# A change to a kernel

A Trainium2 kernel in Tile. Each change is traced through the code before it is run; then its result is given, and at the end why.

## The inputs

From the reference program:

~~~python
D_MODEL = 2048
BATCH = 1
SEQ = 256
DEPTH = 2
D_MIX = D_MODEL
HEAD_DIM = 64
ATTN_WIDTH = D_MIX // 2
N_Q_HEADS = ATTN_WIDTH // HEAD_DIM
N_KV_HEADS = max(1, N_Q_HEADS // 8)
KV_WIDTH = N_KV_HEADS * HEAD_DIM
WINDOW = 128
ATTN_BLOCK = 128
SSM_WIDTH = D_MIX // 4
SSM_GROUP = 16
SSM_GROUPS = SSM_WIDTH // SSM_GROUP
SSM_STATE = 64
DT_MIN = 1e-3
DT_MAX = 1e-1
GMLP_WIDTH = D_MIX - ATTN_WIDTH - SSM_WIDTH
GMLP_CHUNK = 128
GMLP_HEAD = 128
GMLP_GROUPS = GMLP_WIDTH // GMLP_HEAD
D_IN_PROJ = ATTN_WIDTH + 2 * KV_WIDTH + SSM_WIDTH + 2 * GMLP_WIDTH
D_FF = -(-8 * D_MODEL // (3 * 256)) * 256
EPS = 1e-5
kernel_name = "hybrid_parallel_heads_s5_gmlp_swa"
_first_inputs = setup_inputs
_narrow_inputs = setup_inputs
~~~

The reference program's inputs, by name, type and shape:

~~~text
x: float32 [1, 256, 2048]
norm_mix: float32 [2, 2048]
w_in: float32 [2, 2048, 2816]
attn_sinks: float32 [2, 16]
ssm_lam_re: float32 [2, 32, 64]
ssm_lam_im: float32 [2, 32, 64]
ssm_log_dt: float32 [2, 32]
ssm_b_re: float32 [2, 32, 64, 16]
ssm_b_im: float32 [2, 32, 64, 16]
ssm_c_re: float32 [2, 32, 16, 64]
ssm_c_im: float32 [2, 32, 16, 64]
ssm_d: float32 [2, 512]
ssm_w_glu: float32 [2, 512, 512]
gmlp_ln_g: float32 [2, 512]
gmlp_ln_b: float32 [2, 512]
gmlp_w_s: float32 [2, 4, 128, 128]
gmlp_b_s: float32 [2, 4, 128]
out_norm_attn: float32 [2, 1024]
out_norm_ssm: float32 [2, 512]
out_norm_gmlp: float32 [2, 512]
w_out: float32 [2, 2048, 2048]
norm_ffn: float32 [2, 2048]
w_gate: float32 [2, 2048, 5632]
w_up: float32 [2, 2048, 5632]
w_down: float32 [2, 5632, 2048]
norm_final: float32 [2048]
~~~

## The kernel

This version passes the check below. Parts that the changes do not touch are left out, as marked.

~~~python
import contextlib
import math
import numpy as np
import concourse.bass as bass
import concourse.tile as tile
from concourse import bacc, mybir
from concourse.bass_utils import run_bass_kernel_spmd
F32 = mybir.dt.float32
F32R = mybir.dt.float32r
AF = mybir.ActivationFunctionType
ALU = mybir.AluOpType
L = 2
D = 2048
KD = D // 128
DFF = 5632
NFF = DFF // 512
NIN = 2816
EPS = 1e-5
NEG = -3.0e38
MAGIC = 12582912.0
TWO_PI = 2.0 * math.pi
C1 = 6.28125
C2 = float((np.array([TWO_PI - C1], np.float32).view(np.uint32) & np.uint32(0xFFFFF000)).view(np.float32)[0])
C3 = float(np.float32(TWO_PI - C1 - C2))
SIN_SCALE = TWO_PI * (1.0 - 4e-7)
PERM = np.array([4 * (p % 32) + p // 32 for p in range(128)])
FF_SETS = [[0, 1, 2, 3], [4, 5, 6, 7], [8, 9, 10]]
C_K, C_V, C_U, C_ZU, C_ZV = 1024, 1152, 1280, 1792, 2304
def out_tiles():
    order = [(0, 0), (0, 1), (1, 0), (1, 1), None, (0, 3), (1, 3), (0, 2), (1, 2)]
    order += [(2, k) for k in (0, 1, 3, 2)] + [(3, k) for k in (0, 1, 3, 2)]
    return order
def down_parts(s):
    n = len(s)
    if n > 3:
        return [(c, range(n)) for c in range(4)]
    return [(0, range(n - 1)), (1, range(n - 1)), (0, [n - 1]), (1, [n - 1]), (2, range(n)), (3, range(n))]
def stream_plan():
    plan = []
    for l in range(L):
        for c in (0, C_K, 512, C_U, C_ZV, C_ZU):
            w = 256 if c == C_K else 512
            plan += [("w_in", l, k, c, w) for k in range(w // 128)]
        for t in out_tiles():
            plan += [("ssm_w_glu", l, 0, 0, 512)] if t is None else [("w_out", l, t[1], 512 * t[0], 512)]
        for s in FF_SETS:
            for c in s:
                plan += [("w_gate", l, k, 512 * c, 512) for k in range(4)]
                plan += [("w_up", l, k, 512 * c, 512) for k in range(4)]
            for n, part in down_parts(s):
                plan += [("w_down", l, s[i], 512 * n, 512) for i in part]
    return plan
def pack_weights(arrs):
    plan = stream_plan()
    out = np.empty((len(plan), 2, 128, 1024), np.float32)
    for i, (name, l, k, c, w) in enumerate(plan):
        kt = 2048 // w
        blk = arrs[name][l][k * kt * 128:(k + 1) * kt * 128, c:c + w]
        out[i] = blk.reshape(2, kt // 2, 128, w).transpose(0, 2, 1, 3).reshape(2, 128, 1024)
    return out.reshape(-1, 128, 1024)
def cols(a):
    return np.ascontiguousarray(a.reshape(a.shape[0], -1, 128).transpose(2, 0, 1))
def layout(arrs):
    f = np.float32
# ... lines 65 to 88 left out
    def state(a):
        return a.reshape(L, 16, 2, 64).transpose(2, 3, 0, 1).reshape(128, L * 16)
    ldt = np.broadcast_to(arrs["ssm_log_dt"][:, :, None], (L, 32, 64))
    m["prm"] = np.ascontiguousarray(
        np.stack([state(arrs["ssm_lam_re"]), state(arrs["ssm_lam_im"]), state(ldt)], 1))
    def pairs(a):
        return a.reshape(L, 16, 2, 64, 16).transpose(2, 3, 0, 1, 4).reshape(128, L, 4, 4, 16)
    bc = [pairs(arrs["ssm_b_re"]), pairs(arrs["ssm_b_im"]),
          pairs(arrs["ssm_c_re"].swapaxes(2, 3)), pairs(arrs["ssm_c_im"].swapaxes(2, 3))]
    m["bc"] = np.ascontiguousarray(
        np.stack(bc, 0).transpose(2, 3, 1, 0, 4, 5).reshape(L, 4, 128, 256))
    return m
class Split:
    def __init__(self, parts):
        self.parts = parts
    def _at(self, i, k0, k1):
        hi, lo, base = self.parts[k0 // 8 if len(self.parts) > 1 else 0]
        return (hi, lo)[i][:, k0 - base:k1 - base]
    def hi(self, k0, k1):
        return self._at(0, k0, k1)
    def lo(self, k0, k1):
        return self._at(1, k0, k1)
class Homes:
    TAGS = (
        (),
        ('whi', 'wlo'),
        ('xh', 'xl', 'ya', 'yb'),
        ('stash', 'S', 'U4', 'st', 'wst', 'v', 'bb'),
    )
    def __init__(self, pools):
        self.home = {t: p for ts, p in zip(self.TAGS, pools) for t in ts}
        self.rest = pools[0]
    def tile(self, shape, dtype, tag, name, bufs=1):
        return self.home.get(tag, self.rest).tile(shape, dtype, tag=tag, name=name, bufs=bufs)
class Builder:
    def __init__(self, nc, tc, pools, dr):
        self.nc, self.tc, self.dr = nc, tc, dr
        self.const, self.work, self.ps, self.dram = pools
        self.tasks = []
        self.prep_busy = False
        self.used = {}
        self.plan = stream_plan()
    NRAW, NH = 5, 4
    FINE = 3
    LEAD_HI, LEAD_LO = 3, 2
    def stream_init(self):
        self.raw, self.hi, self.lo = {}, {}, {}
        self.n_dma = self.n_hi = self.n_lo = self.cur = 0
        self.total = 2 * len(self.plan)
    def pump(self, most=99):
        nc = self.nc
        while most > 0 and self.n_dma < self.total and self.n_dma < self.n_lo + self.NRAW:
            most -= 1
            j = self.n_dma
            t = self.work.tile([128, 1024], F32, tag="raw", name="raw", bufs=self.NRAW)
            nc.sync.dma_start(out=t, in_=self.dr["wts"][j])
            self.raw[j] = t
            self.n_dma += 1
    def split_hi(self):
        j = self.n_hi
        h = self.work.tile([128, 1024], F32R, tag="whi", name="whi", bufs=self.NH)
        w = 512 if j < self.FINE else 1024
        for o in range(0, 1024, w):
            self.nc.scalar.activation(out=h[:, o:o + w], in_=self.raw[j][:, o:o + w], func=AF.Copy)
        self.hi[j] = h
        self.n_hi += 1
    def split_lo(self):
        j = self.n_lo
        o = self.work.tile([128, 1024], F32R, tag="wlo", name="wlo", bufs=self.NH)
        r = self.raw.pop(j)
        w = 512 if j < self.FINE else 1024
        for i in range(0, 1024, w):
            self.nc.vector.tensor_tensor(out=o[:, i:i + w], in0=r[:, i:i + w], in1=self.hi[j][:, i:i + w], op=ALU.subtract)
        self.lo[j] = o
        self.n_lo += 1
        self.pump()
    def take_half(self):
# ... lines 166 to 168 left out
        self.pump()
        while True:
            a = self.n_hi < self.total and self.n_hi <= i + min(self.LEAD_HI, 1 + i // 2) and self.n_hi < self.n_dma
            if a:
                self.split_hi()
            b = self.n_lo < self.n_hi and self.n_lo <= i + min(self.LEAD_LO, i // 2)
            if b:
                self.split_lo()
            if not (a or b):
                break
        self.cur += 1
        return self.hi[i], self.lo[i]
    def spawn(self, gen, delay=0):
        t = {"g": gen, "w": delay, "done": False}
        self.tasks.append(t)
        return t
    def _step(self, t):
        try:
            w = next(t["g"])
            t["w"] = w if w else 0
        except StopIteration:
            t["done"] = True
            self.tasks.remove(t)
    def tick(self, cap=6):
        n = 0
        for t in list(self.tasks):
            if t["done"]:
                continue
            if t["w"] > 0:
                t["w"] -= 1
            elif n < cap:
                self._step(t)
                n += 1
    def need(self, *ts):
        for t in ts:
            while not t["done"]:
                self.stalls = getattr(self, "stalls", 0) + 1
                self.tick()
    def acc(self):
        return [self.ps.tile([128, 512], F32, tag="acc", name="acc", bufs=4) for _ in range(2)]
    LIMITS = {"side": 4, "sc": 2, "pT": 2, "t4": 4}
    def grab(self, tag):
        while self.used.get(tag, 0) >= self.LIMITS[tag]:
            yield 0
        self.used[tag] = self.used.get(tag, 0) + 1
        if tag == "side":
            return self.ps.tile([128, 512], F32, tag="side", name="side", bufs=4)
        w = {"t4": 1024, "sc": 516}.get(tag, 512)
        return self.work.tile([128, w], F32, tag=tag, name=tag, bufs=self.LIMITS[tag])
    def take(self, tag, n):
        while self.used.get(tag, 0) >= n:
            yield 0
        self.used[tag] = self.used.get(tag, 0) + 1
    def drop(self, tag):
        self.used[tag] -= 1
    def unit(self, acc, xs, k, wh, wl, n, first, last, ms=(0, 1)):
        nc = self.nc
        xh, xl = xs.hi(k, k + 1), xs.lo(k, k + 1)
        for m in ms:
            o = acc[m][:, 0:n]
            a, b = xh[:, 0, 128 * m:128 * m + 128], xl[:, 0, 128 * m:128 * m + 128]
            nc.tensor.matmul(out=o, lhsT=a, rhs=wh, start=first, stop=False)
            nc.tensor.matmul(out=o, lhsT=a, rhs=wl, start=False, stop=False)
            nc.tensor.matmul(out=o, lhsT=b, rhs=wh, start=False, stop=last)
    def dense(self, acc, xs, ks, n=512, first=True, last=True, ready=None):
        per = 1024 // n
        wh = wl = None
        for i, k in enumerate(ks):
            if ready is not None:
                self.need(ready[k])
            if i % per == 0:
                wh, wl = self.take_half()
            o = n * (i % per)
            self.unit(acc, xs, k, wh[:, o:o + n], wl[:, o:o + n], n,
                      first and i == 0, last and i == len(ks) - 1)
            if n == 512 or i % 2:
                self.tick()
    def dense_tail(self, acc, xs, ks):
        ks = list(ks)
        self.dense(acc, xs, ks[:-8], last=False)
        halves = [self.take_half() for _ in range(4)]
        for m in range(2):
            for i, k in enumerate(ks[-8:]):
                wh, wl = halves[i // 2]
                o = 512 * (i % 2)
                self.unit(acc, xs, k, wh[:, o:o + 512], wl[:, o:o + 512], 512, False, i == 7, ms=(m,))
    @staticmethod
    def events():
        return [{"done": False} for _ in range(8)]
    def rstd_from(self, out, ss, scale):
        nc = self.nc
        w = out.shape[-1]
        t = self.work.tile([128, 2], F32, tag="ms", name="ms", bufs=4)[:, 0:w]
        nc.vector.tensor_scalar(out=t, in0=ss, scalar1=scale, scalar2=EPS, op0=ALU.mult, op1=ALU.add)
        nc.gpsimd.tensor_tensor(out=out, in0=t, in1=self.nh[:, 0:w], op=ALU.pow)
    def new_x_norm(self):
        ss = self.work.tile([128, 2, 4], F32, tag="ss", name="ss", bufs=2)
        rs = self.work.tile([128, 2], F32, tag="rs", name="rs", bufs=2)
        return {"ss": ss, "rs": rs, "n": 0, "tasks": {}}
    def x_stats(self, nrm, n):
        nc = self.nc
        junk = yield from self.grab("t4")
        for m in range(2):
            nc.scalar.activation(out=junk[:, 512 * m:512 * m + 512], in_=self.x[:, m, 512 * n:512 * n + 512], func=AF.Square,
                                 accum_out=nrm["ss"][:, m, n:n + 1])
        self.drop("t4")
        nrm["n"] += 1
        if nrm["n"] == 4:
            t = self.work.tile([128, 2], F32, tag="ms", name="ms", bufs=4)
            nc.vector.tensor_reduce(out=t, in_=nrm["ss"], op=ALU.add, axis=mybir.AxisListType.X)
            self.rstd_from(nrm["rs"], t, 1.0 / D)
# ... lines 280 to 294 left out
    def turn_T(self, src, dst, ev, k0, gain):
        nc = self.nc
        yield from self.take("st", 2)
        t = self.work.tile([128, 1024], F32, tag="st", name="turn", bufs=2)
# ... lines 299 to 302 left out
        d = self.dram.tile([4, 32, 4, 256], F32, tag="turned", name="turned", bufs=4)
# ... lines 304 to 310 left out
        q = self.work.tile([128, 1024], F32, tag="qT", name="quad", bufs=2)
# ... lines 312 to 315 left out
        for c in range(0, 8, step):
# ... lines 317 to 319 left out
            if gain is None:
                nc.scalar.activation(out=h, in_=qv[:, c:c + step], func=AF.Copy)
                nc.vector.tensor_tensor(out=o, in0=qv[:, c:c + step], in1=h.bitcast(F32), op=ALU.subtract)
            else:
                g = gain[:, k:k + 1]
                nc.scalar.activation(out=h, in_=qv[:, c:c + step], func=AF.Copy, scale=g)
# ... lines 326 to 328 left out
            if c % 4 == 4 - step:
                ev[(k0 + c // 2) // 2]["done"] = True
        self.drop("qT")
    def x_chunk_turned(self, nrm, ev, n, gofs, l, pre):
        pre()
        yield 0
        yield from self.turn_T(lambda m: self.x[:, m, 512 * n:512 * n + 512], self.X, ev, 4 * n,
                               self.gains[:, l, gofs:gofs + 16])
        yield from self.x_stats(nrm, n)
    def x_chunk(self, nrm, ev, n, gofs, l, pre=None):
        if pre is not None:
            pre()
            yield 8
        yield from self.to_T(lambda k, m: self.x[:, m, 512 * n + 128 * k:512 * n + 128 * k + 128],
                             self.X, ev, 4 * n, 2, self.gains[:, l, gofs:gofs + 16])
        if l == 0 and gofs == 0:
            yield 5 - n
        yield from self.x_stats(nrm, n)
    def evac_T(self, ps, dst, k0, gain):
        nc = self.nc
        if gain is None:
            o = dst.hi(k0, k0 + 2).rearrange("p a b -> p (a b)")
            q = dst.lo(k0, k0 + 2).rearrange("p a b -> p (a b)")
            nc.scalar.activation(out=o, in_=ps, func=AF.Copy)
            nc.vector.tensor_tensor(out=q, in0=ps, in1=o, op=ALU.subtract)
            return
        for i in range(2):
            for kk in range(2):
# ... lines 357 to 359 left out
                if i == 0:
                    nc.scalar.activation(out=h, in_=src, func=AF.Copy, scale=gain[:, k:k + 1])
                else:
                    nc.vector.scalar_tensor_tensor(out=o, in0=src, scalar=gain[:, k:k + 1],
                                                   in1=h.bitcast(F32), op0=ALU.mult, op1=ALU.subtract)
    def small(self, name):
        return self.const.tile([128, 32], F32, name=name, tag=name)
    def reduce_turns(self, dst, src, tmp, mul):
        nc = self.nc
        nc.vector.tensor_scalar(out=tmp, in0=src, scalar1=mul, scalar2=MAGIC, op0=ALU.mult, op1=ALU.add)
        nc.vector.tensor_scalar(out=tmp, in0=tmp, scalar1=MAGIC, scalar2=None, op0=ALU.subtract)
        nc.vector.scalar_tensor_tensor(out=dst, in0=src, scalar=mul, in1=tmp, op0=ALU.mult, op1=ALU.subtract)
    def ssm_small(self):
# ... lines 373 to 378 left out
        TT = lambda o, a, b, op: v.tensor_tensor(out=o, in0=a, in1=b, op=op)
# ... lines 380 to 399 left out
        P = [128, 32, 5]
        self.pfr, self.pfi, self.pfn = [self.const.tile(P, F32, name=n, tag=n) for n in ("pfr", "pfi", "pfn")]
        self.per, self.pei = [self.const.tile([128, 32, 4], F32, name=n, tag=n) for n in ("per", "pei")]
        self.cre, self.cim, self.rho4, self.phh, self.phl = [self.small(n) for n in ("cre", "cim", "rho4", "phh", "phl")]
        A = [(self.pfr[:, :, d], self.pfi[:, :, d]) for d in range(5)]
# ... lines 405 to 444 left out
        hr = self.work.tile([128, 32], F32R, tag="smh", name="smh", bufs=1)
# ... lines 446 to 449 left out
        yield 0
    def ssm_store(self, ct):
        if ct in (0, 3):
            t = self.work.tile([128, 3584], F32, tag="stash", name="stash", bufs=1)
            S = self.work.tile([128, 512], F32, tag="S", name="S", bufs=1)
        else:
            t = self.work.tile([128, 4096], F32, tag=("ya", "yb")[ct - 1], name="stashb", bufs=1)
            S = t[:, 3584:4096]
        st = {"all": t[:, 0:3584], "cs": t[:, 2816:3328], "S": S.rearrange("p (o a b) -> p o a b", o=2, b=64)}
        o = 0
        for nm, w in (("wr", 512), ("wi", 512), ("m", 512), ("gr", 640), ("gn", 640), ("cos", 256), ("sin", 256), ("d0", 256)):
            st[nm] = t[:, o:o + w]
            o += w
        return st
    def ssm_load(self, l, ct):
        st = self.stash[(l, ct)] = self.ssm_store(ct)
        save, turns = self.saved[l][ct]
        for o in range(2):
            self.nc.sync.dma_start(out=st["all"][:, 512 * o:512 * o + 512],
                                   in_=turns[o].rearrange("c (q g) s -> q c (g s)", q=4))
        self.nc.sync.dma_start(out=st["all"][:, 1024:3584], in_=save)
        yield 2
    def load_bc(self):
        if not self.bc_order:
            return
        self.bc = self.work.tile([128, 4, 4, 16], F32, tag="bc", name="bc", bufs=1)
        self.nc.sync.dma_start(out=self.bc.rearrange("p a b c -> p (a b c)"), in_=self.dr["bc"][self.bc_order.pop(0)])
    def ssm_prep(self, l, ct, save=None):
        nc = self.nc
        v, pool = nc.vector, nc.gpsimd
        s0 = 16 * l + 4 * ct
        while self.prep_busy or not self.small_done:
            yield 0
        self.prep_busy = True
        st = self.stash[(l, ct)] = self.ssm_store(ct if save is None else 0 if l else 2)
        bc = self.bc
        slow = 12 if l else 0
        geng = pool if l else v
        c3 = lambda t, n: t[:, s0:s0 + 4].unsqueeze(2).to_broadcast([128, 4, n])
        v3 = lambda t: t.rearrange("p (a b) -> p a b", b=64)
        it = self.iota.unsqueeze(1).to_broadcast([128, 4, 64])
        cs = st["cs"]
        def cmul(eng, out, t, ar, pr, ai, pi, op, nq):
            sh = [128, 4, nq, 16]
            t, o = [z[:, 0:64 * nq].rearrange("p (a q b) -> p a q b", q=nq, b=16) for z in (t, out)]
            e = lambda a: a.unsqueeze(2).to_broadcast(sh)
            f = lambda p: p[:, s0:s0 + 4].unsqueeze(3).to_broadcast(sh)
            eng.tensor_tensor(out=t, in0=e(ai), in1=f(pi), op=ALU.mult)
            eng.tensor_tensor(out=o, in0=e(ar), in1=f(pr), op=ALU.mult)
            eng.tensor_tensor(out=o, in0=o, in1=t, op=op)
        def spread(out, src, n):
            o = out.rearrange("p (a b) -> p a b", b=32)
            i = src[:, 0:16 * n].rearrange("p (a b) -> p a b", b=16)
            for h in range(2):
                nc.scalar.activation(out=o[:, :, 16 * h:16 * h + 16], in_=i, func=AF.Copy, scale=self.half[:, h:h + 1])
        def turn(et):
            if save is not None:
                return None
            ps = yield from self.grab("side")
            for g in range(4):
                nc.tensor.transpose(ps[:, 128 * g:128 * g + 128], et[:, 128 * g:128 * g + 128], self.ident)
            return ps
        def turned(nm, ps, et):
            if save is None:
                nc.scalar.activation(out=st[nm], in_=ps, func=AF.Copy)
                self.drop("side")
                return
            v.transpose(out=st[nm].rearrange("p (q g j) -> p g q j", q=4, g=4),
                        in_=et.rearrange("p (g q j) -> p g q j", g=4, q=4))
        bb = self.work.tile([128, 2, 4, 16], F32, tag="bb", name="bb", bufs=1)
        t4 = st["gn"][:, 320:384].rearrange("p (a b) -> p a b", b=16)
        for o, p, q, op in ((0, 0, 1, ALU.subtract), (1, 1, 0, ALU.add)):
            pool.tensor_tensor(out=bb[:, o], in0=bc[:, p], in1=c3(self.cre, 16), op=ALU.mult)
            pool.tensor_tensor(out=t4, in0=bc[:, q], in1=c3(self.cim, 16), op=ALU.mult)
            pool.tensor_tensor(out=bb[:, o], in0=bb[:, o], in1=t4, op=op)
        cmul(pool, st["d0"], st["wi"][:, 256:512], bb[:, 0], self.per, bb[:, 1], self.pei, ALU.subtract, 4)
        yield 0
        cmul(geng, st["m"], cs, bc[:, 2], self.pfr, bc[:, 3], self.pfi, ALU.subtract, 5)
        cmul(pool, st["wr"], st["gn"], bc[:, 2], self.pfn, bc[:, 3], self.pfr, ALU.subtract, 5)
        cmul(pool, st["wi"][:, 0:256], st["wi"][:, 256:512], bb[:, 1], self.per, bb[:, 0], self.pei, ALU.add, 4)
        yield 1 + slow
        spread(st["gr"], st["m"], 20)
        yield 0
        et = self.work.tile([128, 512], F32, tag="et", name="et", bufs=1)
        spread(et, st["d0"], 16)
        f, g, h = cs[:, 256:512], cs[:, 0:256], st["m"][:, 0:256]
        v.tensor_tensor(out=v3(f), in0=c3(self.phh, 64), in1=it, op=ALU.mult)
        v.tensor_tensor(out=v3(g), in0=c3(self.phl, 64), in1=it, op=ALU.mult)
        yield 0
        ps = yield from turn(et)
        v.tensor_tensor(out=h, in0=f, in1=g, op=ALU.add)
        v.tensor_scalar(out=h, in0=h, scalar1=MAGIC, scalar2=MAGIC, op0=ALU.add, op1=ALU.subtract)
# ... lines 542 to 547 left out
        yield 0
        turned("wr", ps, et)
        et = self.work.tile([128, 512], F32, tag="pt", name="et", bufs=1)
        spread(et, st["wi"], 16)
        yield 0
        nc.scalar.activation(out=st["sin"], in_=f, func=AF.Sin, scale=SIN_SCALE)
        nc.scalar.activation(out=st["cos"], in_=g, func=AF.Sin, scale=-SIN_SCALE, bias=self.hpi)
        yield slow
        ps = yield from turn(et)
        brep = self.work.tile([128, 2, 4, 32], F32, tag="et", name="brep", bufs=1)
        spread(brep.rearrange("p o a b -> p (o a b)"), bb.rearrange("p o a b -> p (o a b)"), 8)
        pool.memset(st["m"][:, 0:96], 0.0)
        pool.tensor_copy(out=v3(st["d0"]), in_=c3(self.rho4, 64))
        pool.memset(v3(st["d0"])[:, :, 0:1], 0.0)
        yield 0
        turned("wi", ps, et)
        yield slow
        ps = yield from self.grab("side")
        for o, nm in ((0, "gr"), (1, "gn")):
            for g in range(4):
                nc.tensor.matmul(out=ps[32 * g:32 * g + 32, 0:128], lhsT=brep[:, o, g],
                                 rhs=st[nm][:, 160 * g:160 * g + 128], start=(o == 0), stop=(o == 1))
        yield 0
        nc.scalar.activation(out=st["m"][:, 96:224], in_=ps[:, 0:128], func=AF.Copy)
        self.drop("side")
        yield 1
        if save is None:
            rows = self.dram.tile([128, 512], F32, tag="rows", name="rows", bufs=2)
        else:
            save, turns = save
            rows = save[:, 0:512]
        for q in range(4):
            nc.sync.dma_start(out=rows[32 * q:32 * q + 32].rearrange("c (g t) -> g c t", g=4),
                              in_=st["m"][:, 96 - 32 * q:224 - 32 * q])
        if save is None:
            yield 2
            nc.sync.dma_start(out=st["m"], in_=rows)
        else:
            for o in (0, 512):
                for a in range(4):
                    nc.sync.dma_start(out=turns[o // 512][:, :, 32 * a:32 * a + 32],
                                      in_=st["all"][32 * a:32 * a + 32, o:o + 512].rearrange("c (r j) -> c r j", j=32))
                    yield 1
            nc.sync.dma_start(out=save[:, 512:2560], in_=st["all"][:, 1536:3584])
        self.prep_busy = False
        yield 1
    def ssm_u(self, acc, rs):
        nc = self.nc
        u = yield from self.grab("t4")
        for m in range(2):
            nc.scalar.activation(out=u[:, 512 * m:512 * m + 512], in_=acc[m], func=AF.Copy, scale=rs[:, m:m + 1])
        yield 0
        U4 = self.work.tile([128, 16, 64], F32, tag="U4", name="U4", bufs=1)
        for m in range(2):
            nc.vector.transpose(out=U4[:, :, 32 * m:32 * m + 32],
                                in_=u[:, 512 * m:512 * m + 512].rearrange("p (a b) -> p a b", b=32))
        self.drop("t4")
        self.yssm = yield from self.grab("t4")
        self.U4 = U4
        yield 1
    def ssm_main(self, l, ct):
        nc = self.nc
        v = nc.vector
        st = self.stash[(l, ct)]
        U4 = self.U4
        ps = yield from self.grab("side")
        for g in range(4):
            for o, nm in ((0, "wr"), (1, "wi")):
                nc.tensor.matmul(out=ps[:, 256 * o + 64 * g:256 * o + 64 * g + 64],
                                 lhsT=st[nm][:, 128 * g:128 * g + 128], rhs=U4[:, 4 * ct + g, :])
        yield 4
        yield from self.take("st", 2)
        stt = self.work.tile([128, 4, 256], F32, tag="st", name="st", bufs=2)
# ... lines 621 to 623 left out
        TT = lambda o, x, y, op: v.tensor_tensor(out=o, in0=x, in1=y, op=op)
# ... lines 625 to 630 left out
        TT(a, a, b, ALU.add)
        TT(c, c, d, ALU.subtract)
        v.tensor_tensor_scan(out=b, data0=st["d0"], data1=a, initial=0.0, op0=ALU.mult, op1=ALU.add)
        v.tensor_tensor_scan(out=d, data0=st["d0"], data1=c, initial=0.0, op0=ALU.mult, op1=ALU.add)
        yield 0
        v3 = lambda t: t.rearrange("p (a b) -> p a b", b=64)
        S = st["S"]
        TT(a, b, cos, ALU.mult)
        TT(c, d, sin, ALU.mult)
        TT(S[:, 0], v3(a), v3(c), ALU.subtract)
        yield 0
        TT(a, d, cos, ALU.mult)
        TT(c, b, sin, ALU.mult)
        TT(S[:, 1], v3(a), v3(c), ALU.add)
        yield 2
        ps = yield from self.grab("side")
        for g in range(4):
            o = ps[:, 64 * g:64 * g + 64]
            nc.tensor.matmul(out=o, lhsT=st["m"][:, 128 * g:128 * g + 128], rhs=U4[:, 4 * ct + g, :],
                             start=True, stop=False)
            o = o[:, 1:64]
            nc.tensor.matmul(out=o, lhsT=st["gr"][:, 160 * g + 32:160 * g + 160], rhs=S[:, 0, g, 0:63],
                             start=False, stop=False)
            nc.tensor.matmul(out=o, lhsT=st["gn"][:, 160 * g + 32:160 * g + 160], rhs=S[:, 1, g, 0:63],
                             start=False, stop=True)
            if g == 1:
                yield 0
        yield 1
        for g in range(4):
            k = 4 * ct + g
            v.scalar_tensor_tensor(out=a[:, 64 * g:64 * g + 64], in0=U4[:, k, :],
# ... lines 662 to 672 left out
    def glu_T(self):
        nc = self.nc
        yb = self.work.tile([128, 2, 8, 256], F32R, tag="yb", name="yb", bufs=1)
        self.Y.parts[1] = (yb[:, 0], yb[:, 1], 8)
        self.y_ready = True
        yield from self.to_T(lambda k, m: self.yssm[:, 512 * m + 128 * k:512 * m + 128 * k + 128],
                             self.Y, self.events(), 8, 2, None)
    def ssm_out(self, l, acc):
        nc = self.nc
        g = yield from self.grab("t4")
        ss = self.work.tile([128, 2], F32, tag="ss2", name="ss2", bufs=4)
        rs = self.work.tile([128, 2], F32, tag="rs2", name="rs2", bufs=4)
# ... lines 685 to 704 left out
    def branch_T(self, l, y, w, rs, k0):
        nc = self.nc
        for m in range(2):
            sl = y[:, w * m:w * m + w]
            nc.scalar.activation(out=sl, in_=sl, func=AF.Copy, scale=rs[:, m:m + 1])
        yield 0
        yield from self.to_T(lambda k, m: y[:, w * m + 128 * k:w * m + 128 * k + 128],
                             self.Y, self.yev, k0, w // 256, self.gains[:, l, 32:48])
    def kv(self, acc, rs):
        nc = self.nc
        yield from self.take("t4", self.LIMITS["t4"])
        k2 = self.work.tile([128, 2, 2, 2, 2, 64], F32R, tag="t4", name="k2", bufs=self.LIMITS["t4"])
        self.v = self.work.tile([128, 2, 128], F32, tag="v", name="v", bufs=1)
# ... lines 718 to 726 left out
        kT = self.work.tile([128, 2, 2, 256], F32R, tag="kT", name="kT", bufs=1)
# ... lines 728 to 739 left out
    def attn(self, l, cq, acc, rs):
        nc = self.nc
        v = nc.vector
        if self.yattn is None:
            self.yattn = self.work.tile([128, 2048], F32, tag="yattn", name="yattn", bufs=1)
        qs = []
        for m in range(2):
            yield from self.take("t4", self.LIMITS["t4"])
            q = self.work.tile([128, 8, 2, 64], F32R, tag="t4", name="q", bufs=self.LIMITS["t4"])
            src = acc[m].rearrange("p (a b) -> p a b", b=64)
            nc.scalar.activation(out=q[:, :, 0], in_=src, func=AF.Copy, scale=rs[:, m:m + 1])
            v.scalar_tensor_tensor(out=q[:, :, 1], in0=src, scalar=rs[:, m:m + 1],
                                   in1=q[:, :, 0].bitcast(F32), op0=ALU.mult, op1=ALU.subtract)
            qs.append(q)
        yield 2
        for m in range(2):
            yield from self.take("qT", 2)
            qT = self.work.tile([128, 8, 128], F32R, tag="qT", name="qT", bufs=2)
# ... lines 758 to 766 left out
            yield 0
            while self.kT is None:
                yield 0
            left = [2 if m == 0 else 4]
            for h0, nh in ([(0, 4), (4, 4)] if m == 0 else [(h, 2) for h in (0, 2, 4, 6)]):
                self.spawn(self.attn_item(l, cq, qT, m, h0, nh, left))
        self.attn_q += 1
        if self.attn_q == 2:
            while self.attn_done < 12:
                yield 0
            ss = self.work.tile([128, 2], F32, tag="ss2", name="ss2", bufs=4)
            rs2 = self.work.tile([128, 2], F32, tag="rs2", name="rs2", bufs=4)
# ... lines 779 to 785 left out
            yield 3
            while not self.main_done[1]:
                yield 0
            ya = self.work.tile([128, 2, 8, 256], F32R, tag="ya", name="ya", bufs=1)
            self.Y.parts[0] = (ya[:, 0], ya[:, 1], 0)
            yield from self.branch_T(l, self.yattn, 1024, rs2, 0)
    def attn_item(self, l, cq, qT, m, h0, nh, left):
# ... lines 793 to 808 left out
        sm = self.work.tile([128, 8, 4], F32, tag="asm", name="asm", bufs=3)
        mx, nm, den = [sm[:, i, 0:nh] for i in range(3)]
# ... lines 811 to 845 left out
    def gmlp_v(self, l, acc, rs):
        nc = self.nc
        v = nc.vector
        wst = self.work.tile([128, 4, 128], F32, tag="wst", name="wst", bufs=1)
        nc.sync.dma_start(out=wst.rearrange("p a b -> p (a b)"), in_=self.dr["wst"][l])
        lngb = yield from self.grab("t4")
        nc.sync.dma_start(out=lngb,
                          in_=self.dr["lngb"][l:l + 1, :].to_broadcast([128, 1024]))
        g = yield from self.grab("t4")
# ... lines 855 to 858 left out
        bst = self.work.tile([128, 2, 6], F32, tag="bst", name="bst", bufs=1)
        mv = self.work.tile([128, 2, 2], F32, tag="mv", name="mv", bufs=1)
        rv = self.work.tile([128, 2], F32, tag="rv", name="rv", bufs=1)
# ... lines 862 to 891 left out
    def gmlp_u(self, l, acc, rs):
# ... lines 893 to 897 left out
        yield 0
        while self.mix is None:
            yield 0
        v.tensor_tensor(out=u, in0=u, in1=self.mix, op=ALU.mult)
        ss = self.work.tile([128, 2], F32, tag="ss2", name="ss2", bufs=4)
        rs2 = self.work.tile([128, 2], F32, tag="rs2", name="rs2", bufs=4)
# ... lines 904 to 909 left out
        yield 0
        while not self.y_ready:
            yield 0
        yield from self.branch_T(l, u, 512, rs2, 12)
        self.drop("t4")
    def ffn_h(self, c, i, ag, au, rs):
        nc = self.nc
        v = nc.vector
        g = yield from self.grab("t4")
        for m in range(2):
            nc.scalar.activation(out=g[:, 512 * m:512 * m + 512], in_=ag[m], func=AF.Silu, scale=rs[:, m:m + 1])
        self.gbuf = g
        yield 0
    def ffn_u(self, i, au, rs):
        nc = self.nc
        v = nc.vector
        g = self.gbuf
        for m in range(2):
            sl = slice(512 * m, 512 * m + 512)
            v.scalar_tensor_tensor(out=g[:, sl], in0=au[m], scalar=rs[:, m:m + 1], in1=g[:, sl],
                                   op0=ALU.mult, op1=ALU.mult)
        yield 0
        yield from self.turn_T(lambda m: g[:, 512 * m:512 * m + 512], self.Y, self.hev, 4 * i, None)
        self.drop("t4")
    def add_x(self, acc, n):
        for m in range(2):
            xs = self.x[:, m, 512 * n:512 * n + 512]
            self.nc.vector.tensor_tensor(out=xs, in0=xs, in1=acc[m], op=ALU.add)
    def build(self):
# ... lines 939 to 941 left out
        W = self.work
        self.x = cst.tile([128, 2, 2048], F32, name="x")
        xh = W.tile([128, 16, 256], F32R, tag="xh", name="xh")
        xl = W.tile([128, 16, 256], F32R, tag="xl", name="xl")
        self.X = Split([(xh, xl, 0)])
        self.Y = Split([None, None])
        self.ident = cst.tile([128, 128], F32, name="ident")
        self.identr = cst.tile([128, 128], F32R, name="identr")
        consts = cst.tile([128, 512], F32, name="consts")
        self.mask, self.keep, self.iota = consts[:, 0:256], consts[:, 256:384], consts[:, 384:448]
        self.half = consts[:, 448:450]
        self.gains = cst.tile([128, L, 48], F32, name="gains")
        self.sinks = cst.tile([128, L, 16], F32, name="sinks")
        self.nsinks = cst.tile([128, L, 16], F32, name="nsinks")
        self.sinks8 = cst.tile([128, L, 16], F32, name="sinks8")
        self.bs = cst.tile([128, 16], F32, name="bs")[:, 0:4 * L].rearrange("p (a b) -> p a b", b=4)
        self.dskip = cst.tile([128, L, 16], F32, name="dskip")
        self.prm = cst.tile([128, 3, 32], F32, name="prm")
        self.nh = cst.tile([128, 2], F32, name="nh")
        self.hpi = cst.tile([128, 1], F32, name="hpi")
        self.stash = {}
        self.stream_init()
        nc.vector.memset(self.nh, -0.5)
# ... lines 965 to 967 left out
        for c in range(2):
            nc.sync.dma_start(out=self.x[:, :, 256 * c:256 * c + 256], in_=dr["x"][0, :, :, 256 * c:256 * c + 256])
        for n in range(1, 4):
            self.pump(1)
            nc.sync.dma_start(out=self.x[:, :, 512 * n:512 * n + 512], in_=dr["x"][n])
        nc.sync.dma_start(out=consts, in_=dr["consts"])
        self.bc_order = [(0, ct) for ct in (3, 0, 1, 2)] + [(1, ct) for ct in range(4)]
        self.load_bc()
        for t, nm in ((self.prm, "prm"), (self.sinks, "sinks"), (self.bs, "bs"), (self.dskip, "dskip")):
            nc.sync.dma_start(out=t, in_=dr[nm])
        nc.scalar.activation(out=self.hpi, in_=self.hpi, func=AF.Copy)
        nc.vector.tensor_copy(out=self.identr, in_=self.ident)
        nrm = self.new_x_norm()
        xev = self.events()
        for n in range(4):
            self.spawn(self.x_chunk(nrm, xev, n, 0, 0), delay=(0, 3, 7, 10)[n])
        self.small_done = False
        preps = {}
        def prep0():
            yield 15
            nc.vector.tensor_scalar(out=self.nsinks, in0=self.sinks, scalar1=-1.0, scalar2=None, op0=ALU.mult)
            nc.vector.tensor_scalar(out=self.sinks8, in0=self.sinks, scalar1=8.0, scalar2=None, op0=ALU.mult)
            yield from self.ssm_small()
            self.small_done = True
            yield from self.ssm_prep(0, 3, save=self.saved[0][3])
        def kept(l, ct):
            a = self.dram.tile([128, 2560], F32, name=f"saved{l}{ct}", tag=f"saved{l}{ct}")
            b = self.dram.tile([2, 32, 16, 128], F32, name=f"turns{l}{ct}", tag=f"turns{l}{ct}")
            return a, b
        self.saved = [[kept(l, ct) for ct in range(4)] for l in range(L)]
        self.spawn(prep0())
        for l in range(L):
            rs = nrm["rs"]
            ready = [xev[k // 2] for k in range(16)]
            for ct in range(3):
                if (l, ct) not in preps:
                    preps[(l, ct)] = self.spawn(self.ssm_load(l, ct) if l else self.ssm_prep(l, ct), delay=l * (13 + 13 * ct))
            D16 = range(16)
            self.y_ready = False
            self.yev = self.events()
            self.mix = self.kT = self.U4 = None
            self.attn_done = self.attn_q = 0
            self.yattn = None
            self.main_done = [False] * 4
            def ssm_one(l, ct):
                while self.U4 is None or not preps[(l, ct)]["done"]:
                    yield 0
                yield from self.ssm_main(l, ct)
                self.main_done[ct] = True
                if ct == 0:
                    preps[(l, 3)] = self.spawn(self.ssm_load(l, 3))
            def ssm_chain(l=l):
                ts = [self.spawn(ssm_one(l, ct)) for ct in range(3)]
                while (l, 3) not in preps:
                    yield 0
                yield from ssm_one(l, 3)
                while not all(self.main_done):
                    yield 0
                yield from self.glu_T()
            a = self.acc()
            self.dense(a, self.X, D16, ready=ready)
            self.spawn(self.attn(l, 0, a, rs))
            a = self.acc()
            self.dense(a, self.X, D16, n=256)
            self.spawn(self.kv(a, rs))
            a = self.acc()
            self.dense(a, self.X, D16)
            self.spawn(self.attn(l, 1, a, rs))
            a = self.acc()
            self.dense(a, self.X, D16)
            self.spawn(self.ssm_u(a, rs))
            tssm = self.spawn(ssm_chain())
            a = self.acc()
            self.dense(a, self.X, D16)
            self.spawn(self.gmlp_v(l, a, rs))
            a = self.acc()
            self.dense(a, self.X, D16)
            self.spawn(self.gmlp_u(l, a, rs))
            rdy = [self.yev[k // 2] for k in range(16)]
            nrm = self.new_x_norm()
            xev = self.events()
            accs, cnt = {}, {}
            for t in out_tiles():
                if t is None:
                    self.need(tssm)
                    a = []
                    for m in range(2):
                        while self.used.get("side", 0) >= 4:
                            self.tick()
                        self.used["side"] = self.used.get("side", 0) + 1
                        a.append(self.ps.tile([128, 512], F32, tag="side", name="side", bufs=4))
                    self.dense(a, self.Y, range(8, 12))
                    self.spawn(self.ssm_out(l, a))
                    continue
                n, kt = t
                f = n not in accs
                if f:
                    accs[n] = self.acc()
                    cnt[n] = 0
                cnt[n] += 1
                self.dense(accs[n], self.Y, range(4 * kt, 4 * kt + 4), first=f, last=cnt[n] == 4, ready=rdy)
                if cnt[n] == 4:
                    self.spawn(self.x_chunk_turned(nrm, xev, n, 16, l, pre=lambda n=n, ac=accs[n]: self.add_x(ac, n)))
            rs = nrm["rs"]
            ready = [xev[k // 2] for k in range(16)]
            if l + 1 < L:
                for ct in range(4):
                    self.spawn(self.ssm_prep(l + 1, ct, save=self.saved[l + 1][ct]), delay=30)
            for si, s in enumerate(FF_SETS):
                self.hev = self.events()
                for i, c in enumerate(s):
                    a = self.acc()
                    self.dense(a, self.X, D16, ready=ready)
                    tgte = self.spawn(self.ffn_h(c, i, a, None, rs))
                    a = self.acc()
                    self.dense(a, self.X, D16)
                    self.need(tgte)
                    self.spawn(self.ffn_u(i, a, rs))
                ns = 4 * len(s)
                rdy = [self.hev[k // 2] for k in range(ns)]
# ... lines 1088 to 1092 left out
                for n, part in down_parts(s):
                    a = accs[n] if n in accs else self.acc()
                    fresh = n not in accs
                    accs[n] = a
                    if last and l + 1 == L and n == 3:
                        self.dense_tail(a, self.Y, range(ns))
                    else:
                        ks = [4 * i + j for i in part for j in range(4)]
                        self.dense(a, self.Y, ks, ready=rdy, first=fresh, last=ks[-1] == ns - 1)
                    if part[-1] != len(s) - 1:
                        continue
                    if not last:
                        def add(n=n, a=a):
                            yield 0
                            self.add_x(a, n)
                        self.spawn(add())
                    elif l + 1 < L:
                        self.spawn(self.x_chunk_turned(nrm, xev, n, 0, l + 1, pre=lambda n=n, a=a: self.add_x(a, n)))
                    else:
                        if n == 0:
                            nf = []
                            for i in range(2):
                                while self.used.get("t4", 0) >= 4:
                                    self.tick()
                                self.used["t4"] += 1
                                nf.append(self.work.tile([128, 1024], F32, tag="t4", name="nf", bufs=4))
                                nc.sync.dma_start(out=nf[i], in_=dr["nfin"][0:1, 1024 * i:1024 * i + 1024].to_broadcast([128, 1024]))
                            sqs = []
                            while self.used.get("t4", 0) >= 4:
                                self.tick()
                            self.used["t4"] += 1
                            junk = self.work.tile([128, 1024], F32, tag="t4", name="junk", bufs=4)
                        def fin(m, n=n, a=a):
                            xs = self.x[:, m, 512 * n:512 * n + 512]
                            nc.vector.tensor_tensor(out=xs, in0=xs, in1=a[m], op=ALU.add)
                            nc.scalar.activation(out=junk[:, 512 * m:512 * m + 512], in_=xs, func=AF.Square,
                                                 accum_out=nrm["ss"][:, m, n:n + 1])
                        def times_nf(m, n=n):
                            xs = self.x[:, m, 512 * n:512 * n + 512]
                            nc.vector.tensor_tensor(out=xs, in0=xs, in1=nf[n // 2][:, 512 * (n % 2):512 * (n % 2) + 512],
                                                    op=ALU.mult)
                        def fin2(fin=fin, times_nf=times_nf):
                            for m in range(2):
                                fin(m)
                                times_nf(m)
                                yield 0
# ... lines 1139 to 1142 left out
        base = self.work.tile([128, 2], F32, tag="ms", name="ms", bufs=4)
# ... lines 1144 to 1146 left out
        for m in range(2):
            r = nrm["rs"][:, m:m + 1]
            t = self.work.tile([128, 2], F32, tag="ms", name="ms", bufs=4)
# ... lines 1150 to 1162 left out
def build_program(shapes):
    nc = bacc.Bacc("TRN2", target_bir_lowering=False, num_devices=1, dynamic_dma_scratch_size=1024)
    dr = {n: nc.dram_tensor(n, s, F32, kind="ExternalInput").ap() for n, s in shapes.items()}
    dr["out"] = nc.dram_tensor("out", (2, 128, D), F32, kind="ExternalOutput").ap()
    with tile.TileContext(nc) as tc:
        with contextlib.ExitStack() as st:
            pool = lambda name, **kw: st.enter_context(tc.tile_pool(name=name, bufs=1, **kw))
            cst = pool("const")
            homes = Homes([pool(f"work{i}") for i in range(len(Homes.TAGS))])
            ps = pool("ps", space=bass.MemoryType.PSUM)
            dram = pool("dram", space=bass.MemoryType.DRAM)
            with tc.manual_schedule():
                b = Builder(nc, tc, (cst, homes, ps, dram), dr)
                b.build()
    return nc, b
def kernel(**inputs):
    arrs = {k: np.asarray(v) for k, v in inputs.items()}
    m = layout(arrs)
    nc, _ = build_program({k: v.shape for k, v in m.items()})
    nc.finalize()
    r = run_bass_kernel_spmd(nc, [m], core_ids=[0])
    o = np.asarray(r.results[0]["out"])
    res = np.empty((2, 128, D), np.float32)
    res[:, PERM] = o
    return res.reshape(1, 256, D)
~~~

## The check

Each version is built for the chip and then run in the instruction-level simulator with its race detector on. The run must end, and the outputs must be finite and agree with the reference within bounds. A version can fail by a data race, a semaphore race, a deadlock, NaN or inf, wrong values, a read of memory that it has not written, or a refusal by the build. The simulator fills memory that was never written with NaN and refuses most reads of bytes that still belong to an earlier tile. Tile gives a tile its slot at its first write; tiles of one tag take their slots in the order in which the code first writes them, while other ready work may be reordered; a deadlock over slots is found when the kernel is built.

## Change 1, to the kernel above

~~~diff
--- before.py
+++ after.py
@@ -462,12 +462,18 @@
             o += w
         return st
     def ssm_load(self, l, ct):
+        rest, turns, flag = self.saved[l][ct]
+        while not flag:
+            yield 0
         st = self.stash[(l, ct)] = self.ssm_store(ct)
-        save, turns = self.saved[l][ct]
-        for o in range(2):
-            self.nc.sync.dma_start(out=st["all"][:, 512 * o:512 * o + 512],
-                                   in_=turns[o].rearrange("c (q g) s -> q c (g s)", q=4))
-        self.nc.sync.dma_start(out=st["all"][:, 1024:3584], in_=save)
+        st["ready"] = True
+        if l:
+            for o in range(2):
+                self.nc.sync.dma_start(out=st["all"][:, 512 * o:512 * o + 512],
+                                       in_=turns[o].rearrange("c (q g) s -> q c (g s)", q=4))
+        else:
+            self.nc.sync.dma_start(out=st["all"][:, 0:1024], in_=turns)
+        self.nc.sync.dma_start(out=st["all"][:, 1024:3584], in_=rest)
         yield 2
     def load_bc(self):
         if not self.bc_order:
@@ -503,19 +509,19 @@
             for h in range(2):
                 nc.scalar.activation(out=o[:, :, 16 * h:16 * h + 16], in_=i, func=AF.Copy, scale=self.half[:, h:h + 1])
         def turn(et):
-            if save is not None:
+            if l:
                 return None
             ps = yield from self.grab("side")
             for g in range(4):
                 nc.tensor.transpose(ps[:, 128 * g:128 * g + 128], et[:, 128 * g:128 * g + 128], self.ident)
             return ps
         def turned(nm, ps, et):
-            if save is None:
+            if l:
+                v.transpose(out=st[nm].rearrange("p (q g j) -> p g q j", q=4, g=4),
+                            in_=et.rearrange("p (g q j) -> p g q j", g=4, q=4))
+            else:
                 nc.scalar.activation(out=st[nm], in_=ps, func=AF.Copy)
                 self.drop("side")
-                return
-            v.transpose(out=st[nm].rearrange("p (q g j) -> p g q j", q=4, g=4),
-                        in_=et.rearrange("p (g q j) -> p g q j", g=4, q=4))
         bb = self.work.tile([128, 2, 4, 16], F32, tag="bb", name="bb", bufs=1)
         t4 = st["gn"][:, 320:384].rearrange("p (a b) -> p a b", b=16)
         for o, p, q, op in ((0, 0, 1, ALU.subtract), (1, 1, 0, ALU.add)):
@@ -570,27 +576,31 @@
         yield 0
         nc.scalar.activation(out=st["m"][:, 96:224], in_=ps[:, 0:128], func=AF.Copy)
         self.drop("side")
+        self.prep_busy = False
+        self.spawn(self.place(st, save, l))
+    def place(self, st, save, l):
+        queue = self.nc.sync
         yield 1
+        rows = save[0][:, 0:512] if save else self.dram.tile([128, 512], F32, tag="rows", name="rows", bufs=2)
+        for q in range(4):
+            queue.dma_start(out=rows[32 * q:32 * q + 32].rearrange("c (g t) -> g c t", g=4),
+                            in_=st["m"][:, 96 - 32 * q:224 - 32 * q])
+        yield 1 if save else 2
         if save is None:
-            rows = self.dram.tile([128, 512], F32, tag="rows", name="rows", bufs=2)
+            queue.dma_start(out=st["m"], in_=rows)
+            st["ready"] = True
+            return
+        rest, turns, flag = save
+        queue.dma_start(out=rest[:, 512:2560], in_=st["all"][:, 1536:3584])
+        if l:
+            for o in range(2):
+                for a in range(4):
+                    yield 1
+                    queue.dma_start(out=turns[o][:, :, 32 * a:32 * a + 32],
+                                    in_=st["all"][32 * a:32 * a + 32, 512 * o:512 * o + 512].rearrange("c (r j) -> c r j", j=32))
         else:
-            save, turns = save
-            rows = save[:, 0:512]
-        for q in range(4):
-            nc.sync.dma_start(out=rows[32 * q:32 * q + 32].rearrange("c (g t) -> g c t", g=4),
-                              in_=st["m"][:, 96 - 32 * q:224 - 32 * q])
-        if save is None:
-            yield 2
-            nc.sync.dma_start(out=st["m"], in_=rows)
-        else:
-            for o in (0, 512):
-                for a in range(4):
-                    nc.sync.dma_start(out=turns[o // 512][:, :, 32 * a:32 * a + 32],
-                                      in_=st["all"][32 * a:32 * a + 32, o:o + 512].rearrange("c (r j) -> c r j", j=32))
-                    yield 1
-            nc.sync.dma_start(out=save[:, 512:2560], in_=st["all"][:, 1536:3584])
-        self.prep_busy = False
-        yield 1
+            queue.dma_start(out=turns, in_=st["all"][:, 0:1024])
+        flag.append(True)
     def ssm_u(self, acc, rs):
         nc = self.nc
         u = yield from self.grab("t4")
@@ -643,6 +653,8 @@
         TT(c, b, sin, ALU.mult)
         TT(S[:, 1], v3(a), v3(c), ALU.add)
         yield 2
+        while "ready" not in st:
+            yield 0
         ps = yield from self.grab("side")
         for g in range(4):
             o = ps[:, 64 * g:64 * g + 64]
@@ -992,8 +1004,8 @@
             yield from self.ssm_prep(0, 3, save=self.saved[0][3])
         def kept(l, ct):
             a = self.dram.tile([128, 2560], F32, name=f"saved{l}{ct}", tag=f"saved{l}{ct}")
-            b = self.dram.tile([2, 32, 16, 128], F32, name=f"turns{l}{ct}", tag=f"turns{l}{ct}")
-            return a, b
+            b = self.dram.tile([2, 32, 16, 128] if l else [128, 1024], F32, name=f"turns{l}{ct}", tag=f"turns{l}{ct}")
+            return a, b, []
         self.saved = [[kept(l, ct) for ct in range(4)] for l in range(L)]
         self.spawn(prep0())
         for l in range(L):
~~~

### Trace

1. The diff, hunk by hunk.
 - `ssm_load`: unpacks three items, polls `flag`, sets `st["ready"]`. For l = 0 it loads 0:1024 plainly from a [128, 1024] `turns`; for l = 1 it keeps the rearranged loads. It touches tags `stash`, `S`, `ya`, `yb` and DRAM `saved`/`turns`.
 - `turn`/`turned`: the choice of transpose path goes from `save` to `l`, so saved prep (0, 3) now uses the PE and PSUM tag `side`.
 - End of `ssm_prep`: `self.prep_busy = False` and `self.spawn(self.place(...))` now come right after the ScalarE copy into `st["m"]`. The row and save DMAs move into `place`, a separate task.
 - `place`: same tiles, in the order rows, rest, then turns; `flag.append(True)` ends it.
 - `ssm_main`: polls `"ready" in st` before the second `side` grab.
 - `kept`: the l = 0 `turns` shape changes and a list is added.

2. `ssm_load` at l = 0. The only caller is `preps[(l, 3)] = self.spawn(self.ssm_load(l, 3))`, after main of ct 0. `saved[0][3]` has `turns` of [128, 1024], written by `queue.dma_start(out=turns, in_=st["all"][:, 0:1024])` and read back in the same shape. Columns 0:512 of `rest` come from `rows = save[0][:, 0:512]` and 512:2560 from `st["all"][:, 1536:3584]`. The load's 1024:3584 is 2560 columns, so every byte has a writer, and `flag` is appended after all of these are traced. This closes.

3. `turn`/`turned` for (0, 3). The generator grabs `side` and transposes four 128-column blocks of `et` into one 2 KiB bank; `turned` copies it out and drops it. The unsaved l = 0 preps already use this path. The loader matches: a plain copy of the already turned `wr` and `wi`. For l = 1, `v.transpose` still runs and the DRAM turn layout is unchanged. Balanced.

4. `"ready"` in `ssm_main`. For l = 0, ct 0..2, `place` sets it after `queue.dma_start(out=st["m"], in_=rows)`. For loaded tiles `ssm_load` sets it at once, and the loads are traced before the task's end, which `preps[(l, ct)]["done"]` guards. The first matmul group of `ssm_main` reads only `wr` and `wi`, complete when the prep ends. For l = 0 this holds.

5. The moved `prep_busy`. What did it protect? For l = 1, `self.ssm_store(ct if save is None else 0 if l else 2)` gives `ssm_store(0)` for all four saved preps: tag `stash`, [128, 3584], `bufs=1`. One slot serves four tiles. Earlier, `prep_busy` stayed True until the last save DMA had been traced, so each tile's last read preceded the next tile's first write in the code.

6. Now by hand, preps (1,0)..(1,3), spawned in that order with delay 30. Each waits in `while self.prep_busy or not self.small_done: yield 0`, which leaves its `w` at 0. (1,0) takes tile A. At its end it sets `prep_busy = False` and spawns `place`, appended at the tail of `self.tasks`.

7. Question: can `place` for A be traced before (1,1) starts? `tick` walks a snapshot `list(self.tasks)`, so the new task is not in the current tick. (1,1) stands after (1,0) in that snapshot and steps in the same tick unless the cap of 6 has been reached. If the cap stops it, the next tick reaches (1,1) before `place`, since it is earlier in the list. The first step of `place` only does `yield 1`, costing two more ticks before its first DMA. On every schedule of ticks (1,1) therefore goes first.

8. What (1,1) emits in that first step: `ssm_store` makes tile B with tag `stash`. Then `pool.tensor_tensor(out=t4, ...)` writes `st["gn"][:, 320:384]`, part of B, and `cmul(pool, st["d0"], ...)` writes more. This is B's first write. A has not yet been read by any of: four row DMAs from `st["m"]`, one from `st["all"][:, 1536:3584]`, eight from `st["all"][32 * a:32 * a + 32, ...]`. B needs the slot that A frees only after those thirteen reads, all later in the code.

9. Could the queues still resolve it, with GpSimd waiting while SyncE's queue gets through A's reads? Tick counts for `place`, from its first step: rows after about 2 ticks, rest after about 4, then eight turn DMAs two ticks apart, so the last at about 20. For (1,1): after the first step, a step with pool cmuls, then `yield 1 + slow` with `slow = 12`, so `spread(st["gr"], ...)` on ScalarE is emitted about 15 ticks after its start. That is a ScalarE write into B, ahead of A's last turn DMAs.

10. Behind that spread on ScalarE come `split_hi` copies of the weight stream. `split_lo` needs those `hi` halves and then calls `pump`, which puts `nc.sync.dma_start(out=t, in_=self.dr["wts"][j])` on the same sync queue. `raw` has `NRAW = 5` slots, so a weight DMA pumped after `split_lo` needs the raw slot that split frees. The Trainium skill gives ScalarE as strict FIFO and says a DMA's semaphore wait happens on the issuing sequencer before dispatch. So: the spread waits for B's slot, B's slot waits for A's last turn DMA, that DMA sits behind a weight DMA, and the weight DMA waits for a split behind the spread. The exact ticks depend on dense calls ticking between half-tile takes, which happens at every 512-wide unit, with one half-tile taken per two units. Several takes fall in those five ticks and beyond.

11. Does the slot rule need that queue cycle? A first write of B is placed before A's remaining accesses, with one slot, and the schedule is `manual_schedule`. Either the allocator follows the code order and finds A unreleased with its readers behind B's write, or it lets queues run and reaches step 10's cycle. Both are waits over the slot. A silent overwrite of A would require B to receive A's bytes without A's release, contrary to the slot rule.

12. Does the same pattern appear at l = 0? (0, 3) uses tag `yb`; the next users are (0, 0) in `stash` and (0, 1) in `ya`, and (0, 2) in `yb` only two whole preps later. The `place` of (0, 3) is about 6 ticks long, each prep well over ten. No collision. `rows` has `bufs=2` and its tiles are read within one `place`.

13. `bb`, `et`, `pt` and `S`: `place` reads none of them, and each prep's reads of `bb`, `et` and `pt` are traced before `prep_busy` clears. Left-out lines 542 to 547 lie inside the prep and cannot move `place` earlier. The new DMAs have a legal shape: a plain [128, 1024].

14. Weighing. Data, shapes and DRAM coverage hold. The fault is the early `prep_busy = False` at l = 1: the single `stash` slot is claimed by the next prep's first write before the old tile's save DMAs appear in the code. This ordering holds on every tick schedule and is met at build, before any value is computed. The forecast is a deadlock over the slot.

Verdict before the run: it deadlocks (chance of passing: 6 in 100).

### Result

The version deadlocked.

~~~text
DeadlockException: Deadlock detected!
Tile stash_3919 (needed by I-3923, InstTensorTensor from kernel.py::529) is waiting for a slot of tag 'stash' (without tag= or offset=, a tile's tag is its name) of pool 'work3' (bufs=1); all of that tag's slots are held by stash_3273.
Tile raw_4119 (needed by I-4120, InstDMACopy from kernel.py::144) is waiting for a slot of tag 'raw' (without tag= or offset=, a tile's tag is its name) of pool 'work0' (bufs=5); all of that tag's slots are held by raw_4005, raw_4029, raw_4053, raw_4072, raw_4093.
If the tiles on a line above must be live at the same time, raise bufs= for their tag or give some of them another tag.
  line 1193, in kernel: nc, _ = build_program({k: v.shape for k, v in m.items()})
  line 1179, in build_program: with tile.TileContext(nc) as tc:
~~~

## Trying a fix

Steps 5 to 8 found it: stash_3919, first written by the t4 multiply at line 529, needs the single slot held by stash_3273, whose save DMAs come later; raw_4119 waits behind. At l = 1, `prep_busy` must stay set through `place`.

~~~diff
--- before.py
+++ after.py
@@ -577,6 +577,10 @@
         nc.scalar.activation(out=st["m"][:, 96:224], in_=ps[:, 0:128], func=AF.Copy)
         self.drop("side")
-        self.prep_busy = False
-        self.spawn(self.place(st, save, l))
+        if l:
+            yield from self.place(st, save, l)
+            self.prep_busy = False
+        else:
+            self.prep_busy = False
+            self.spawn(self.place(st, save, l))
     def place(self, st, save, l):
         queue = self.nc.sync
~~~

At l = 1 every read of the old `stash` tile is now traced before the next prep can write its successor. Layer 0 keeps the early release, where `yb`, `stash` and `ya` keep successive stores apart. Inlining lengthens each layer-1 prep by a few ticks; at roughly 75 ticks each, four fit in more than 500 feed-forward ticks. The remaining risk is a fault in the new layer-0 turn path or timing that the deadlock hid. Chance of passing: 86 in 100.

The patched version passed the check.

The run confirms that the early release of `prep_busy` at layer 1 was the fault and that the new layer-0 path builds and agrees; no run tested that path alone, and the patched version was not run on a chip.

The patch cures the fault. It gives up the separate `place` task and early release at layer 1. The cause's "must stay set" is too strong: a wait before `ssm_store` on `place`'s end would also do. "By a few ticks" is 20 against the failing version (2 + 2 + 16), and 2 against the kernel before the change.

## Why change 1 failed

What decides the case is when the one `stash` slot comes free. That a slot is given at first write comes from the statement of the check; that it is freed only after the tile's last access is how Tile releases a tile, which the check does not state. Before the change, the late `self.prep_busy = False`, placed after the last save DMA, kept each layer-1 store's reads ahead of the next store's first write.

On a chip. The build stops while the instructions are being ordered, so no program exists and nothing reaches a chip.

The trace in hindsight. The forecast of a deadlock was right. Steps 5 to 8 decided it, and step 10 supplied the likely ring, which the `raw` line of the message supports.

Step 10's "those five ticks" mixes two origins: with both started in one tick and no cap delay, the spread comes at tick 15 and the last turn DMA at 21, so six. Step 12's "each prep well over ten" is 11 ticks on the printed yields at layer 0; left-out lines 542 to 547 could add some, and the conclusion stands.

Step 11 left open whether the allocator refuses the order itself or the queues close a ring; the `raw` line points to the ring. The message does not say which two preps met; (1,0) and (1,1) are likely.

The fix's "roughly 75 ticks each" is 67 on the printed yields of the patched version. Four such preps still fit in the feed-forward part of layer 0, which has 528 dense ticks (352 + 176).

To carry over. When a busy flag is cleared earlier and the remaining reads move into a spawned task, check whether the next holder of that flag first-writes a tile whose tag has no other free slot before those reads are emitted, and whether their queue also carries work that depends on the blocked engines.
